# A change to a kernel

A Trainium2 kernel in Tile. Each change is traced through the code before it is run; then its result is given, and at the end why.

## The inputs

From the reference program:

~~~python
D_MODEL = 1024
BATCH = 1
SEQ = 256
DEPTH = 2
N_MIXERS = 2
N_META = 16
D_FF = 2816
CONV_WIDTH = 3
HEAD_DIM = 64
V_DIM = 2 * HEAD_DIM
N_HEADS = D_MODEL // (2 * HEAD_DIM)
ROT_DIM = HEAD_DIM // 4
ROPE_THETA = 500000.0
Q_BLOCK = 128
FRONT_PAD = Q_BLOCK - N_META
N_CONV_LAYERS = (DEPTH + N_MIXERS - 1) // N_MIXERS
N_ATTN_LAYERS = DEPTH // N_MIXERS
NORM_EPS = 1e-6
SUBLN_EPS = 1e-5
NEG_INF = -1e30
HGRN_HEADS = 4
HGRN_KEY = 128
HGRN_VAL = 128
HGRN_KW = HGRN_HEADS * HGRN_KEY
HGRN_VW = HGRN_HEADS * HGRN_VAL
HGRN_CHUNK = 64
POOL_WINDOWS = (2, 4, 8, 16)
POOL_GROUP = 128
POOL_WIDTH = POOL_GROUP * len(POOL_WINDOWS)
FOX_HEADS = 16
FOX_HEAD_DIM = 64
FOX_WIDTH = FOX_HEADS * FOX_HEAD_DIM
FOX_BLOCK = 128
EVEN_IN = 2 * HGRN_KW + 2 * HGRN_VW + 2 * POOL_WIDTH
EVEN_MIX = HGRN_VW + POOL_WIDTH
ODD_IN = 4 * FOX_WIDTH + FOX_HEADS
N_EVEN = (DEPTH + 1) // 2
N_ODD = DEPTH // 2
EPS = 1e-6
_drawn_inputs = setup_inputs
def setup_inputs(seed=0):
    out = dict(first_inputs(seed))
    for name, value in second_inputs(seed + 1).items():
        if name != "x":
            out[name + "_2"] = value
    return out
def setup_inputs(seed=0):
    import zlib
    import numpy as np
    out = dict(_drawn_inputs(seed))
    spreads = {}
    factors = {'attn_subln_g': 4.893,
     'ln_ffn2': 3.231,
     'norm_g_2': 5.641,
     'ada_b_2': 5.787,
     'hgrn_lb_2': 8.0,
     'hgrn_onorm_g_2': 8.0,
     'pool_scale_2': 8.0,
     'fox_b_f_2': 4.202,
     'fox_qnorm_g_2': 8.0,
     'fox_knorm_g_2': 8.0}
    for name, (base, spread) in spreads.items():
        noise = np.random.default_rng([zlib.crc32(name.encode()), seed]).standard_normal(out[name].shape)
        drawn = base * np.exp(spread * noise) if base else spread * noise
        out[name] = __import__('jax').numpy.asarray(drawn.astype(out[name].dtype))
    for name, factor in factors.items():
        out[name] = (out[name] * factor).astype(out[name].dtype)
    return out
~~~

## The kernel

This version passes the check below. Parts that the changes do not touch are left out, as marked.

~~~python
import math
from collections import deque
from contextlib import ExitStack
import numpy as np
import concourse.bass as bass
import concourse.tile as tile
from concourse import mybir
F32 = mybir.dt.float32
F32R = mybir.dt.float32r
BF16 = mybir.dt.bfloat16
U32 = mybir.dt.uint32
AF = mybir.ActivationFunctionType
ARS = AF.Abs_reciprocal_sqrt
ALU = mybir.AluOpType
AX = mybir.AxisListType
P = 128
D = 1024
KT = D // P
NMETA = 16
T = 272
TX = 256
DFF = 2816
FT = DFF // P
SUB = 16
UNIT = 8
NCHUNK = 201
NUNIT = 401
NH = 6
NL = 5
ROW = 320
XCOL, HCOL = 16, 0
WARM_SUMS, WARM_NORM, WARM_START = 4, 14, 24
LAMBDA_INIT = 0.8 - 0.6 * math.exp(-0.3)
LEVELS = (1, 2, 4, 8, 16, 32, 64)
WINDOWS = (2, 4, 8, 16)
class Cols:
    def __init__(self):
        self.at, self.n = {}, 0
    def add(self, name, n):
        self.at[name] = (self.n, self.n + n)
        self.n += n
CV = Cols()
# ... lines 43 to 61 left out
CT = Cols()
# ... lines 63 to 70 left out
    def put(name, v):
        c, o = (CT, t) if name in CT.at else (CT2, t2)
        a, b = c.at[name]
        o[: v.shape[0], a:b] = v.reshape(v.shape[0], -1)
# ... lines 75 to 93 left out
        same = p[:, None] // (2 * m) == p[None, :] // (2 * m)
# ... lines 95 to 100 left out
class Weights:
    def __init__(self, nc, pool, src):
        self.nc, self.pool, self.src = nc, pool, src
        self.plan = []
        self.raw, self.h, self.l = {}, {}, {}
        self.c = self.hn = self.ln = 0
    def load(self, parts=(SUB,), between=None):
        t = self.pool.tile([P, SUB * P], F32, tag="raw", name=f"raw{self.c}", bufs=3)
        a = 0
        for n in parts:
            b = a + n * P
            self.nc.sync.dma_start(out=t[:, a:b], in_=self.src[self.c, :, a:b])
            a = b
            if between and (f := between.pop(0)):
                f()
        self.raw[self.c] = t
        self.c += 1
    def chunk(self, c):
        while self.c <= min(c + 1, NCHUNK - 1):
            self.load()
        return self.raw[c]
    def part(self, u):
        w = UNIT * P
        return self.chunk(u // 2)[:, (u % 2) * w : (u % 2 + 1) * w]
    def split(self, uh, ul):
        while self.hn <= min(uh, NUNIT - 1):
            u, self.hn = self.hn, self.hn + 1
            r = self.part(u)
            self.h[u] = self.pool.tile([P, UNIT * P], F32R, tag="wh", name=f"wh{u}", bufs=NH)
            self.nc.scalar.copy(self.h[u], r)
        while self.ln <= min(ul, NUNIT - 1):
            u, self.ln = self.ln, self.ln + 1
            r = self.part(u)
            self.l[u] = self.pool.tile([P, UNIT * P], F32R, tag="wl", name=f"wl{u}", bufs=NL)
            self.nc.vector.tensor_tensor(out=self.l[u], in0=r, in1=self.h[u].bitcast(F32), op=ALU.subtract)
    def ahead(self):
        u = (len(self.plan) - 1) // UNIT
        self.split(u + NH - 1, u + NL - 1)
    def half(self, a):
        if a == 0:
            self.h[0] = self.pool.tile([P, UNIT * P], F32R, tag="wh", name="wh0", bufs=NH)
            self.l[0] = self.pool.tile([P, UNIT * P], F32R, tag="wl", name="wl0", bufs=NL)
            self.hn = self.ln = 1
        s = slice(a * UNIT * P // 2, (a + 1) * UNIT * P // 2)
        r = self.part(0)[:, s]
        self.nc.scalar.copy(self.h[0][:, s], r)
        self.nc.vector.tensor_tensor(out=self.l[0][:, s], in0=r, in1=self.h[0][:, s].bitcast(F32), op=ALU.subtract)
    def take(self, key):
        i = len(self.plan)
        self.plan.append(key)
        u, s = divmod(i, UNIT)
        if s == 0 and u > 0:
            self.split(u + NH - 2, u + NL - 2)
        return self.h[u][:, s * P : (s + 1) * P], self.l[u][:, s * P : (s + 1) * P]
def build(tc, nc, ap, stop=99):
    V, A, G, PE, S = nc.vector, nc.scalar, nc.gpsimd, nc.tensor, nc.sync
    mult, add, sub = ALU.mult, ALU.add, ALU.subtract
    def stt(out, a, s, b, op0, op1, **k):
        V.scalar_tensor_tensor(out=out, in0=a, scalar=s, in1=b, op0=op0, op1=op1, **k)
    def tt(e, out, a, b, op):
        e.tensor_tensor(out=out, in0=a, in1=b, op=op)
    def ts(e, out, a, s1, op0, s2=None, op1=None):
        if op1 is None:
            e.tensor_scalar(out=out, in0=a, scalar1=s1, scalar2=None, op0=op0)
        else:
            e.tensor_scalar(out=out, in0=a, scalar1=s1, scalar2=s2, op0=op0, op1=op1)
    sets = {AF.Silu: "silu_and_others", AF.Sigmoid: "sigmoid_and_others", AF.Exp: "natural_log_exp_and_others", AF.Ln: "natural_log_exp_and_others", ARS: "abs_reciprocal_sqrt_and_small"}
    loaded = [None]
    def table(f):
        if f in sets and loaded[0] != sets[f]:
            loaded[0] = sets[f]
            A.preload_act_table_set(sets[f])
    def act(out, a, f, **k):
        table(f)
        A.activation(out=out, in_=a, func=f, **k)
    glob = tc.tile_pool(name="glob", bufs=1)
    psp = tc.tile_pool(name="psum", bufs=4, space=bass.MemoryType.PSUM)
    with glob as gp, psp as ps, tc.tile_pool(name="tmp", bufs=2) as tp, tc.manual_schedule():
        def acc(tag="acc"):
            return ps.tile([P, 512], F32, tag=tag, name=tag)
        block1 = ExitStack()
        bp = block1.enter_context(tc.tile_pool(name="block1", bufs=1))
        def tmp(tag, n=T, dt=F32, bufs=2, pool=None):
            return (pool or tp).tile([P, n], dt, tag=tag, name=tag, bufs=bufs)
        cv = gp.tile([P, CV.n], F32, name="cv")
        ct = gp.tile([P, CT.n], F32, name="ct")
        H = gp.tile([P, KT, T], F32, name="H")
        xparts = [gp.tile([P, KT * ROW], F32R, name=n) for n in ("xh", "xl")]
        def rows(t, a, n, w=ROW):
            return t.rearrange("p (k t) -> p k t", t=w)[:, :, a : a + n]
        xh = xl = None
        def place_x(n):
            nonlocal xh, xl
            if n == T:
                xh, xl = (rows(t, XCOL, T) for t in xparts)
            else:
                xh, xl = (t[:, XCOL : XCOL + KT * n].rearrange("p (k t) -> p k t", t=n) for t in xparts)
        place_x(T)
        fs = bp.tile([P, KT, T], F32, name="fs")
        W = Weights(nc, gp, ap["wst"])
# ... lines 201 to 207 left out
        W.load()
        def cvc(name, j=0, n=1):
            a = CV.at[name][0] + j
            return cv[:, a : a + n]
        def ctc(name, a=0, n=None):
            lo, hi = CT.at[name]
            return ct[:, lo + a : (hi if n is None else lo + a + n)]
        ones, ident = ctc("ones"), ctc("ident")
        V.memset(ones, 1.0)
        sm = gp.tile([P, 16], F32, name="sm")
# ... lines 218 to 221 left out
        eps6, eps5, epsD, _, least = (sm[:, i : i + 1] for i in range(5))
        half = gp.tile([P, 4 * KT], F32, name="half")
        for n, (i, w) in enumerate(((0, "ffn1"), (0, "ffn2"), (1, "ffn1"), (1, "ffn2"))):
            ts(V, half[:, n * KT : (n + 1) * KT], cvc(f"{w}{i}1", 0, KT), 0.5, mult)
        mod = gp.tile([P, 2, 24], F32, name="mod")
        idle = gp.tile([P, 256], BF16, name="idle")
        G.memset(idle, 0.0)
        def warm(n):
            if n:
                p = acc("m")
                for _ in range(n):
                    PE.matmul(p[:, :256], idle[:, :P], idle, start=True, stop=True)
        def mm3(out, w, a, b, start, stop):
            PE.matmul(out, w[0], a, start=start, stop=False)
            PE.matmul(out, w[0], b, start=False, stop=False)
            PE.matmul(out, w[1], a, start=False, stop=stop)
        def ada(dp):
            cond = dp.tile([P, D], F32, name="cond")
# ... lines 240 to 244 left out
            def load(i):
                if i < len(steps):
                    raws[i] = dp.tile([P, D], F32, tag="aw", name="aw", bufs=2)
                    S.dma_start(out=raws[i], in_=ap["ada"][steps[i]])
# ... lines 249 to 261 left out
        identb, trib = gp.tile([P, P], BF16, name="identb"), gp.tile([P, P], BF16, name="trib")
        lam, lt = gp.tile([P, 4], F32, name="lam"), tmp("bt", bufs=3)[:, :64]
        lbt = gp.tile([P, 6, 4], F32, name="lbt")
# ... lines 265 to 288 left out
        def root(out, src, dim, epscol, direct):
            if direct:
                act(out, src, ARS, scale=1.0 / dim, bias=epscol)
            else:
                act(out, src, AF.Ln, scale=1.0 / dim, bias=epscol)
                act(out, out, AF.Exp, scale=-0.5)
# ... lines 295 to 311 left out
        def rstd(*a, **k):
            g = rstd_stages(*a, **k)
            while True:
                try:
                    next(g)
                except StopIteration as e:
                    return e.value
        class Stats:
            def __init__(self, n):
                self.n, self.k, self.last = n, 0, None
                self.sacc = tmp("sacc")[:, :n]
            def add(self, src, last=False):
                if self.k == 0:
                    act(self.sacc, src, AF.Square)
                else:
                    sq = tmp("sq", bufs=3)[:, : self.n]
                    act(sq, src, AF.Square)
                    if last:
                        self.last = sq
                    else:
                        tt(G, self.sacc, self.sacc, sq, add)
                self.k += 1
            def sums(self):
                pm = acc("m")[:, : self.n]
                PE.matmul(pm, ones, self.sacc, start=True, stop=self.last is None)
                if self.last is not None:
                    PE.matmul(pm, ones, self.last, start=False, stop=True)
                return pm
        def post_tile(st, p, k, tok, gpost):
            st.add(p, k == KT - 1)
            act(fs[:, k, tok], p, AF.Copy, scale=gpost[:, k : k + 1])
# ... lines 343 to 369 left out
            def update(k):
                h = H[:, k, tok]
                if st is not None:
                    t = tmp("bt", bufs=3)[:, :n]
                    stt(t, fs[:, k, tok], -16.0, r, mult, mult)
                    tt(V, h, h, t, add)
                return h
            def low(k):
                if first and k == 0:
                    tt(G, xl[:, 0, dst], x0, xh[:, 0, dst].bitcast(F32), sub)
                else:
                    stt(xl[:, k, dst], H[:, k, tok], gpre[:, k : k + 1], xh[:, k, dst].bitcast(F32), mult, sub)
# ... lines 382 to 396 left out
            def final():
                if not last and not prologue:
                    low(KT - 1)
                if first:
                    pre.add(update(0))
# ... lines 402 to 409 left out
        def pre_rstd(pre, n, direct=False):
            return rstd(pre.sums(), n, D, 1e-6, eps6, tag="rpre", direct=direct)
        active = []
        def slot():
            for g in list(active):
                if next(g, 1) == 1:
                    active.remove(g)
        def dense(keys, rhs, n, tag="acc"):
            p = acc(tag)[:, :n]
            for k, key in enumerate(keys):
                a, b = rhs(k)
                mm3(p, W.take(key), a, b, k == 0, k == len(keys) - 1)
                if k == 3 and active:
                    slot()
            return p
# ... lines 425 to 445 left out
        def xrhs(tok):
            return lambda k: (xh[:, k, tok], xl[:, k, tok])
        def ready_rhs(oh, ol, ready):
            def rhs(k):
                while k not in ready:
                    slot()
                return oh[:, k], ol[:, k]
            return rhs
        side = deque()
        def side_step():
            if side:
                try:
                    next(side[0])
                except StopIteration:
                    side.popleft()
        def ffn(i, name, tok, pre, gpost, between=None):
            n = tok.stop - tok.start
            with tc.tile_pool(name="ffn", bufs=1) as fp:
                w = n if n == TX else ROW
                hh, hl = (rows(fp.tile([P, FT * w], F32R, name=m), HCOL, n, w) for m in ("hh", "hl"))
# ... lines 466 to 469 left out
                def part1(j, pg, pu):
                    t1 = tmp("f1", pool=bp)[:, :n]
                    tt(V, t1, pg, r, mult)
                    s = tmp("f2", pool=bp)[:, :n]
                    act(s, t1, AF.Silu)
                    tt(G, s, s, r, mult)
                    state[j] = (s, pu)
                def part2(j):
                    s, pu = state.pop(j)
                    hid = tmp("f3", pool=bp)[:, :n]
                    tt(V, hid, s, pu, mult)
                    act(hh[:, j], hid, AF.Copy)
                    tt(V, hl[:, j], hid, hh[:, j].bitcast(F32), sub)
                def norm():
                    nonlocal r
                    r = pre_rstd(pre, n, True)
# ... lines 486 to 523 left out
                return st
        def out_proj(wname, rhs, n, finish, order=None, mid=None, ahead=True, tags=("acc",) * 4):
            keys = lambda m: [(wname, 0, k, m) for k in range(KT)]
            for m, p in enumerate(dense_group([keys(m) for m in range(4)], rhs, n, order, tags)):
                finish(m, p)
            for m in range(4, KT):
                p = dense(keys(m), rhs, n)
                if m == KT - 2 and mid:
                    table(mid)
                if m == KT - 1 and ahead:
                    W.ahead()
                finish(m, p)
        def conv(pre):
            tok = slice(0, T)
            with tc.tile_pool(name="conv", bufs=1) as cp:
                oh, ol = (rows(cp.tile([P, KT * ROW], F32R, name=m), 0, T) for m in ("oh", "ol"))
                ub = [cp.tile([P, T + 2], F32, name=f"ub{j}") for j in range(2)]
# ... lines 541 to 544 left out
                def evac(j, pb, pc, px):
                    t1 = tmp("f1", pool=bp)
                    tt(V, t1, pc, r, mult)
                    t2 = tmp("f2", pool=bp)
                    tt(V, t2, t1, px, mult)
                    u = ub[j % 2]
                    tt(G, u[:, 2:], t2, r, mult)
                    br = tmp("f3", pool=bp)
                    tt(V, br, pb, r, mult)
                    yield
                    y = tmp("cy", pool=cp)
                    ts(V, y, u[:, 2:], cvc("convw2", j), mult)
                    stt(y, u[:, 1 : T + 1], cvc("convw1", j), y, mult, add)
                    stt(y, u[:, 0:T], cvc("convw0", j), y, mult, add)
                    m = tmp("cm", pool=cp)
                    tt(G, m, br, y, mult)
                    yield
                    yield
                    act(oh[:, j], m, AF.Copy)
                    yield
                    tt(V, ol[:, j], m, oh[:, j].bitcast(F32), sub)
                def start(*a):
                    g = evac(*a)
                    next(g)
                    active.append(g)
                r = None
                def norm():
                    nonlocal r
                    r = pre_rstd(pre, T, True)
# ... lines 574 to 591 left out
        def diff_attention(pre):
            full, tok = slice(0, T), slice(NMETA, T)
            with tc.tile_pool(name="attn", bufs=1) as cp:
                oh = cp.tile([P, KT, TX], F32R, name="aoh")
                ol = cp.tile([P, KT, TX], F32R, name="aol")
                C = cp.tile([P, T], F32, name="ropec")
                Sn = cp.tile([P, T], F32, name="ropes")
                swap = [i + 8 if i < 8 else i - 8 if i < 16 else i for i in range(32)]
                def raw(p, n, tag):
                    t = cp.tile([P, n], F32, tag=tag + "0", name=tag + "0", bufs=2)
                    act(t, p, AF.Copy)
                    return t
                qz = [[cp.tile([P, TX], F32, name=f"qz{b}{c}") for c in range(2)] for b in range(2)]
                am2 = [cp.tile([P, 2 * P], F32, name=f"atm{b}") for b in range(3)]
                vm2 = [cp.tile([P, P], F32, name=f"vtm{b}") for b in range(3)]
# ... lines 607 to 611 left out
                def rope(t, tk, n, tag, e=G, halves=None):
                    sh = tmp("sh", pool=cp)[:, :n]
                    V.stream_shuffle(out=sh, in_=t, mask=swap)
                    out = cp.tile([P, n], F32, tag=tag + "2", name=tag + "2", bufs=2)
# ... lines 616 to 625 left out
                def values(h, v):
# ... lines 627 to 634 left out
                    vt = cp.tile([P, 2 * P], F32, tag="vt", name="vt", bufs=3)
# ... lines 636 to 641 left out
                def key(h, k0):
                    yield
                    ks[h] = rope(k0, full, T, "k")
                def head(h, q0):
# ... lines 646 to 652 left out
                    ex0 = cp.tile([P, 2, 144], F32, tag="ex0", name="ex0", bufs=2)
                    ex1 = cp.tile([P, 2, T], F32, tag="ex1", name="ex1", bufs=2)
                    st4 = cp.tile([P, 12], F32, tag="st4", name="st4", bufs=2)
# ... lines 656 to 665 left out
                    ts(V, st4[:, 0:4], st4[:, 0:4], 0.125, mult)
                    if not fast:
                        yield
                    for i, (tl, c, sc) in enumerate(views):
                        act((ex0 if tl == 0 else ex1)[:, c], sc, AF.Exp, bias=st4[:, i : i + 1], scale=0.125, accum_out=st4[:, 4 + i : 5 + i])
                    if not fast:
                        yield
                    V.reciprocal(out=st4[:, 8:12], in_=st4[:, 4:8])
                    ab = []
                    for tl, ex in ((0, ex0), (1, ex1)):
                        tt(V, st4[:, 9 + 2 * tl : 10 + 2 * tl], st4[:, 9 + 2 * tl : 10 + 2 * tl], nlam, mult)
                        ts(V, ex[:, 0], ex[:, 0], st4[:, 8 + 2 * tl : 9 + 2 * tl], mult)
                        stt(ex[:, 0], ex[:, 1], st4[:, 9 + 2 * tl : 10 + 2 * tl], ex[:, 0], mult, add)
                        ab.append(ex[:, 0])
                    yield
# ... lines 681 to 689 left out
                    at = cp.tile([P, 3 * P], F32, tag="at", name="at", bufs=3)
# ... lines 691 to 694 left out
                    if h < KT - 2:
                        yield
                    while h not in vts:
                        yield
                    vt = vts[h]
# ... lines 700 to 703 left out
                    sq = cp.tile([P, TX], F32, tag="osq", name="osq", bufs=1)
                    act(sq, po, AF.Square)
                    o = cp.tile([P, TX], F32, tag="o", name="o", bufs=2)
# ... lines 707 to 710 left out
                    if fast:
                        rn = rstd(pn, TX, P, 1e-5, eps5)
                    else:
                        rn = rstd(pn, TX, P, 1e-5, eps5, newton=G)
                        yield
                        if h < KT - 2:
                            yield
                    stt(o, o, sg, rn, mult, mult)
                    act(oh[:, h], o, AF.Copy)
                    if not fast:
                        yield
                    tt(V, ol[:, h], o, oh[:, h].bitcast(F32), sub)
                    ready.add(h)
                ready = set()
# ... lines 725 to 727 left out
                def value(h, p):
                    v = cp.tile([P, T], F32, tag="v", name="v", bufs=2)
                    tt(V, v, p, r, mult)
                    active.append(values(h, v))
                r = None
                def norm():
                    nonlocal r
                    r = pre_rstd(pre, T)
# ... lines 736 to 762 left out
                st = Stats(TX)
                out_proj("attn_w_o", ready_rhs(oh, ol, ready), TX, lambda m, p: post_tile(st, p, m, tok, cvc("mix11", 0, KT)), mid=ARS, tags=("acc", "acc", "acc", "m"))
                assert not active
                return st
        tok2, cols2, N2 = slice(NMETA, T), slice(2, 2 + TX), 2 + TX
        x2 = lambda k: (xh[:, k, :N2], xl[:, k, :N2])
        A2 = gp.tile([P, 2, KT], F32, name="A2")
        sh2 = gp.tile([P, KT, 2], F32, name="sh2")
        def modulation(l):
            stt(A2[:, l], mod[:, l, KT : 2 * KT], 1.0, cvc(f"ng{l}", 0, KT), add, mult)
            V.tensor_copy(sh2, mod[:, l, :KT].unsqueeze(2).to_broadcast([P, KT, 2]))
            act(xh[:, :, 0:2], sh2, AF.Copy)
            tt(V, xl[:, :, 0:2], sh2, xh[:, :, 0:2].bitcast(F32), sub)
        evp = [None]
        def scaled(p, r):
            cc = tmp("cc", 1, bufs=6)
            V.tensor_copy(cc, p[:, 0:1])
            t = tmp("ev", TX, bufs=3, pool=evp[0])
            tt(V, t, p[:, cols2], r, mult)
            return t, cc
        def evac(p, r, use):
            t, cc = scaled(p, r)
            def later():
                yield
                use(t, cc)
            g = later()
            next(g)
            active.append(g)
        def even_mixer(pre):
            with tc.tile_pool(name="even", bufs=1) as cp:
                evp[0] = cp
                inner = ExitStack()
                hp = inner.enter_context(tc.tile_pool(name="hgrn", bufs=1))
                new = lambda name, *shape, dt=F32, **k: cp.tile([P, *shape], dt, name=name, **k)
                newh = lambda name, *shape, dt=F32, **k: hp.tile([P, *shape], dt, name=name, **k)
                lev = newh("lev", len(LEVELS), P)
                cnt = new("cnt", 4, TX)
                pw = new("pw", 4, P)
                a, b = CT2.at["lev"]
                S.dma_start(out=lev, in_=ap["ctab2"][:, a:b])
                a, b = CT2.at["cnt"]
                S.dma_start(out=cnt, in_=ap["ctab2"][:, a:b])
                S.dma_start(out=pw, in_=ap["poolw"])
                both = new("eo", 32 + 2 * KT * TX, dt=F32R)[:, 32:].rearrange("p (s k t) -> p s k t", s=2, t=TX)
                oh, ol = both[:, 0], both[:, 1]
                ready = set()
                sga, sgb = new("sga", 4, TX), new("sgb", 4, TX)
                cum, q = newh("cum", 4, TX), newh("hq", 4, TX)
                ck = newh("ck", 4, TX)
                vt = new("hvt", 4, 2, P)
                pm = new("hpm", 4, 2, P)
                pc = new("hpc", 4, P)
                pads = [new(f"pad{i}", 16 + TX) for i in range(4)]
                for t in pads:
                    G.memset(t[:, :16], 0.0)
# ... lines 818 to 824 left out
                done = {"diagonal": 0, "q": 0, "levels": 0, "v": 0, "norms": 0}
                silu, raw = set(), []
                def split_o(k, o):
                    act(oh[:, k], o, AF.Copy)
                    yield
                    tt(V, ol[:, k], o, oh[:, k].bitcast(F32), sub)
                    ready.add(k)
                def pooled(j, pads, e):
                    yield
                    w, a = 1, 0
                    while w < WINDOWS[j]:
                        b = 1 if a != 1 else 2
                        tt(e, pads[b][:, 16:], pads[a][:, 16:], pads[a][:, 16 - w : 16 - w + TX], add)
                        a, w = b, 2 * w
                    t = new("pl", TX, tag="pl", bufs=3)
                    tt(e, t, pads[a][:, 16:], cnt[:, j], mult)
                    tt(e, t, t, pads[0][:, 16:], sub)
                    for _ in range(4):
                        yield
                    while (5, j) not in silu:
                        yield
                    pp = acc("m")[:, :TX]
                    PE.matmul(pp, pw[:, j], t, start=True, stop=True)
                    yield
                    stt(t, pp, cvc("pscale", j), sgb[:, j], mult, mult)
                    yield
                    yield from split_o(4 + j, t)
                cumf = flat(cum)
                todo = (1, 2, 4, 8, 16, 32, 64, 128)
                def gates():
                    yield
                    for h in range(4):
                        act(cum[:, h], cum[:, h], AF.Identity, scale=oml[:, h : h + 1], bias=lb[:, h : h + 1])
                    ts(V, cum, cum, 2.0**-63, ALU.max, 1.0, ALU.min)
                    yield
                    ts(V, kk, cum, -1.0, mult, 1.0, add)
                    act(cum, cum, AF.Ln)
                    act(ck, kk, AF.Ln, bias=least)
                    yield
                    V.tensor_tensor_scan(out=cumf, data0=reset, data1=cumf, initial=0.0, op0=mult, op1=add)
                    tt(V, ck, cum, ck, sub)
                    yield
                    for i, m in enumerate(todo):
                        while i - done["levels"] >= 4 or i == 3 and not done["diagonal"]:
                            yield
                        active.append(level(m))
                        if i == 0:
                            active.append(diagonal())
                        yield
                    while done["levels"] < len(todo) or done["v"] < 4:
                        yield
                    inner.close()
                    hp2 = inner.enter_context(tc.tile_pool(name="hgrn_out", bufs=1))
                    for h in (0, 2):
                        active.append(heads(h, hp2))
                        yield
                        yield
                def level(m):
                    x = newh("hx", 4, TX, tag="hx", bufs=4)
                    v4 = lambda t: t.rearrange("p h (b two m) -> p (h b) two m", two=2, m=m)
                    if m <= 32:
                        c, k, xv = v4(cum), v4(ck), v4(x)
                        mid = c[:, :, 0, m - 1 : m].to_broadcast([P, 4 * TX // (2 * m), m])
                        tt(G, xv[:, :, 0], mid, k[:, :, 0], sub)
                        tt(V, xv[:, :, 1], c[:, :, 1], mid, sub)
                        yield
                        act(x, x, AF.Exp)
                    else:
                        part = lambda t, i, n=1: t[:, :, 64 * i : 64 * (i + n)]
                        last = lambda i: cum[:, :, 64 * i + 63 : 64 * i + 64].to_broadcast([P, 4, 64])
                        if m == 64:
                            for i in (0, 2):
                                tt(G, part(x, i), last(i), part(ck, i), sub)
                            yield
                            for i in range(2):
                                act(v4(x)[:, :, i], v4(cum)[:, :, 1] if i else v4(x)[:, :, 0], AF.Exp)
                        else:
                            s01 = newh("s01", 4, 1)
                            tt(G, s01, last(0)[:, :, 0:1], last(1)[:, :, 0:1], add)
                            tt(G, part(x, 0), s01.to_broadcast([P, 4, 64]), part(ck, 0), sub)
                            tt(G, part(x, 1), last(1), part(ck, 1), sub)
                            tt(V, part(x, 3), part(cum, 3), last(2), add)
                            yield
                            act(part(x, 2), part(cum, 2), AF.Exp)
                            act(part(x, 3), part(x, 3), AF.Exp)
                            act(part(x, 0, 2), part(x, 0, 2), AF.Exp)
                    yield
                    while done["q"] < 4:
                        yield
                    tt(V, v4(x)[:, :, 1], v4(x)[:, :, 1], v4(q)[:, :, 1], mult)
                    yield
                    yield
                    if m == 1:
                        yield
                    if m == 128:
                        p = acc("m")
                        for h in range(4):
                            PE.matmul(p[:, h * P : (h + 1) * P], x[:, h, :P], x[:, h, P:], start=True, stop=True)
                        act(pc.rearrange("p h t -> p (h t)"), p, AF.Copy)
                    else:
                        while not done["diagonal"]:
                            yield
                        mask = lev[:, LEVELS.index(m)].bitcast(U32).unsqueeze(1).to_broadcast([P, 4, P])
                        for hh in range(2):
                            if hh:
                                yield
                            out, pv = scores(hh, x, x)
                            V.copy_predicated(out, mask, pv)
                    done["levels"] += 1
                def scores(hh, a, b):
                    p = acc("m")
                    for i in range(4):
                        h, s = 2 * hh + i // 2, slice(i % 2 * P, (i % 2 + 1) * P)
                        PE.matmul(p[:, i * P : (i + 1) * P], a[:, h, s], b[:, h, s], start=True, stop=True)
                    return pm[:, 2 * hh : 2 * hh + 2].rearrange("p h c t -> p (h c) t"), p.rearrange("p (i t) -> p i t", t=P)
                def diagonal():
                    while done["q"] < 4:
                        yield
                    yield
                    yield
                    yield
                    for hh in range(2):
                        out, pv = scores(hh, kk, q)
                        tt(V, out, pv, ident.unsqueeze(1).to_broadcast([P, 4, P]), mult)
                    done["diagonal"] = 1
                def values(h, it):
                    yield
                    yield
                    pt = acc("m")
                    for c in range(2):
                        PE.transpose(pt[:, c * P : (c + 1) * P], it[:, c * P : (c + 1) * P], ident)
                    act(vt[:, h].rearrange("p c t -> p (c t)"), pt[:, :TX], AF.Copy)
                    done["v"] += 1
                def gating():
                    while raw:
                        part, h = raw.pop(0)
                        t = (sga if part == 3 else sgb)[:, h]
                        act(t, t, AF.Silu)
                        silu.add((part, h))
                        yield
                def heads(h0, hp2):
                    po = acc("m")
                    for i in range(2):
                        h, c = h0 + i, i * TX
                        PE.matmul(po[:, c : c + P], vt[:, h, 0], pm[:, h, 0], start=True, stop=True)
                        PE.matmul(po[:, c + P : c + TX], vt[:, h, 0], pc[:, h], start=True, stop=False)
                        PE.matmul(po[:, c + P : c + TX], vt[:, h, 1], pm[:, h, 1], start=False, stop=True)
                    sq = hp2.tile([P, 2 * TX], F32, tag="hsq", name="hsq", bufs=2)
                    act(sq, po, AF.Square)
                    o = hp2.tile([P, 2 * TX], F32, tag="ho", name="ho", bufs=2)
                    act(o, po, AF.Copy)
                    yield
                    pn = acc("m")
                    PE.matmul(pn, ones, sq, start=True, stop=True)
                    yield
                    g = rstd_stages(pn, 2 * TX, P, 1e-6, eps6, newton=G, pool=hp2)
                    next(g)
                    done["norms"] += 1
                    if h0:
                        active.append(gating())
                    yield
                    rn = yield from g
                    yield
                    yield
                    yield
                    yield
                    for i in range(2):
                        h, v = h0 + i, o[:, i * TX : (i + 1) * TX]
                        stt(v, v, cvc("onorm", h), rn[:, i * TX : (i + 1) * TX], mult, mult)
                    while (3, h0 + 1) not in silu:
                        yield
                    yield
                    for i in range(2):
                        h, v = h0 + i, o[:, i * TX : (i + 1) * TX]
                        tt(G, v, v, sga[:, h], mult)
                    yield
                    yield
                    yield
                    for i in range(2):
                        yield from split_o(h0 + i, o[:, i * TX : (i + 1) * TX])
                def use(part, h, t, cc):
                    if part == 0:
                        act(q[:, h], t, AF.Identity, bias=cc)
                        done["q"] += 1
                    elif part == 2:
                        it = tmp("sq", bufs=3)[:, :TX]
                        act(it, t, AF.Identity, bias=cc)
                        active.append(values(h, it))
                    elif part == 4:
                        act(pads[h % 2][0][:, 16:], t, AF.Identity, bias=cc)
                        active.append(pooled(h, pads[h % 2], G))
                    else:
                        late = done["norms"] == 2
                        act((sga if part == 3 else sgb)[:, h], t, AF.Silu if late else AF.Identity, bias=cc)
                        silu.add((part, h)) if late else raw.append((part, h))
                r = None
                def norm():
                    nonlocal r
                    r = pre_rstd(pre, TX, True)
                fs4 = dense_group([keys(j) for j in (4, 5, 6, 7)], x2, N2)
                norm()
                for h in range(4):
                    t, cc = scaled(fs4[h], r)
                    act(cum[:, h], t, AF.Sigmoid, bias=cc)
                early = [dense(keys(j), x2, N2, "m") for j in range(2)]
                active.append(gates())
                for j in (0, 1, 2, 3, 8, 9, 10, 11, 12, 13, 19, 14, 18, 15, 17, 16, 23, 22, 21, 20):
                    p = early.pop(0) if early else dense(keys(j), x2, N2)
                    evac(p, r, lambda t, cc, j=j: use(*divmod(j, 4), t, cc))
                    slot()
                pre = Stats(TX)
                modulation(1)
                def low(m):
                    stt(xl[:, m, cols2], H[:, m, tok2], A2[:, 1, m : m + 1], xh[:, m, cols2].bitcast(F32), mult, sub)
                def finish(m, p):
                    table(AF.Ln)
                    h = H[:, m, tok2]
                    stt(h, p, mod[:, 0, 2 * KT + m : 2 * KT + m + 1], h, mult, add)
                    if stop > 6:
                        g = A2[:, 1, m : m + 1]
                        if m:
                            low(m - 1)
                        act(xh[:, m, cols2], h, AF.Copy, scale=g)
                        pre.add(h)
                        if m == KT - 1:
                            low(m)
                out_proj("even_w_out_2", ready_rhs(oh, ol, ready), TX, finish, ahead=False, tags=("acc", "acc", "acc", "m"))
                assert not active
                inner.close()
                return pre
        def odd_mixer(pre):
            with tc.tile_pool(name="odd", bufs=1) as cp:
                evp[0] = cp
                new = lambda name, *shape, dt=F32, **k: cp.tile([P, *shape], dt, name=name, **k)
                both = new("oo", 32 + 2 * KT * TX, dt=F32R)[:, 32:].rearrange("p (s k t) -> p s k t", s=2, t=TX)
                oh, ol = both[:, 0], both[:, 1]
                ready = set()
                sg = new("osg", KT, TX)
                sel = new("sel", 16, dt=F32R)
                tt(G, sel, ident[:, 0:16], ident[:, 32:48], add)
                qz = [[new(f"oqz{b}{i}", TX) for i in range(2)] for b in range(2)]
                for b in range(2):
                    G.memset(qz[b][0][64:], 0.0)
                    G.memset(qz[b][1][:64], 0.0)
                row = lambda name, n=TX, dt=F32: cp.tile([16, n], dt, name=name)
# ... lines 1070 to 1072 left out
                nc2 = cp.tile([P, 384], F32R, name="nc2")
                G.memset(nc2.bitcast(F32), 0.0)
                nch, ncl = nc2[:16], nc2[32:48]
                cq = new("cq", 2, 16)
                blk = ctc("blk")
                def log_forget(t, cc):
                    act(cc[:16], cc[:16], AF.Identity, bias=cvc("bf")[:16])
                    act(z, t[:16], AF.Identity, bias=cc[:16])
                    yield
                    stt(mn, z, -1.0, z, mult, ALU.min)
                    yield
                    act(e, mn, AF.Exp)
# ... lines 1085 to 1089 left out
                    yield
                    stt(e, u, -1.0, e, add, sub)
                    stt(z, z, 0.0, mn, ALU.min, sub)
                    tt(V, z, z, e, add)
                    V.tensor_tensor_scan(out=cf, data0=on, data1=z, initial=0.0, op0=mult, op1=add)
# ... lines 1095 to 1102 left out
                    for dst, src in ((slice(0, P), cf[:, :P]), (slice(P, 3 * P), cf)):
                        stt(ncl[:, dst], src, -1.0, nch[:, dst].bitcast(F32), mult, sub)
                    V.tensor_copy(cq.rearrange("p c h -> p (c h)"), p[:, :32])
                    for j in range(KT):
                        while j >= done[0]:
                            yield
                        act(sg[:, j], sg[:, j], AF.Silu, bias=cg[:, j : j + 1])
# ... lines 1110 to 1112 left out
                done = [0, 0]
                cg = new("cg", KT)
                vts = {}
                def values(j, v):
                    yield
                    pt = acc("m")
                    for c in range(2):
                        PE.transpose(pt[:, c * P : (c + 1) * P], v[:, c * P : (c + 1) * P], ident)
                    vt = new("fvt", 2, P, tag="fvt", bufs=3)
                    act(vt.rearrange("p c t -> p (c t)"), pt[:, :TX], AF.Copy)
                    yield
                    vts[j] = vt
                def pair(j, qk, sq):
                    last = j == KT - 1
                    yield
                    while not done[1]:
                        yield
                    pn = acc("m")
# ... lines 1131 to 1139 left out
                    for i in range(2):
                        d = slice(64 * i, 64 * i + 64)
                        stt(qz[j % 2][i][d], qk[d, 0], qg8[d], w[d, :TX], mult, mult)
                    stt(qk[:, 1], qk[:, 1], cvc("kg"), w[:, TX:], mult, mult)
                    yield
                    yield
                    work = []
                    for i in range(2):
# ... lines 1148 to 1154 left out
                        PE.matmul(sc[:, 2 * P :], identb, trib, start=False, stop=True)
                        ex = new("ex", 3 * P, tag="ex", bufs=4)
                        st = new("fst", 6, tag="fst", bufs=4)
                        V.tensor_reduce(out=st[:, 0:1], in_=sc[:, :P], axis=AX.X, op=ALU.max, negate=True)
                        V.tensor_reduce(out=st[:, 1:2], in_=sc[:, P:], axis=AX.X, op=ALU.max, negate=True)
                        tt(V, st[:, 0:2], st[:, 0:2], cq[:, :, h], sub)
                        tt(V, st[:, 0:2], st[:, 0:2], cq[:, :, h], add)
                        work.append((sc, ex, st))
# ... lines 1163 to 1178 left out
                    for sc, ex, st in work:
                        pe = acc("m")
                        for c in range(3):
                            PE.transpose(pe[:, c * P : (c + 1) * P], ex[:, c * P : (c + 1) * P], ident)
                        et = new("et", 3 * P, tag="et", bufs=4)
                        act(et, pe[:, : 3 * P], AF.Copy)
                        ets.append(et)
                    while j not in vts:
                        yield
                    yield
                    vt = vts[j]
                    po = acc("m")[:, :TX]
                    for c in range(2):
                        for i, et in enumerate(ets):
                            d = slice(64 * i, 64 * i + 64)
                            PE.matmul(po[d, c * P :], vt[:, c, d], et[:, 2 * P :] if c else et[:, : 2 * P], start=c == 0, stop=c == 1)
                    o = new("fo", TX, tag="fo", bufs=2)
                    tt(V, o, po, sg[:, j], mult)
                    yield
                    act(oh[:, j], o, AF.Copy)
                    if not last:
                        yield
                    tt(V, ol[:, j], o, oh[:, j].bitcast(F32), sub)
                    ready.add(j)
                keys = lambda j: [("odd_w_in_2", 0, k, j) for k in range(KT)]
# ... lines 1204 to 1216 left out
                def value(j):
                    def use(t, cc):
                        v = new("fv", TX, tag="fv", bufs=2)
                        act(v, t, AF.Identity, bias=cc)
                        active.append(values(j, v))
                    evac(dense(keys(2 * KT + j), x2, N2), r, use)
                    slot()
                for j in range(KT):
                    qk = new("qk", 2, TX, tag="qk", bufs=3)
                    sq = new("fsq", 2, TX, tag="fsq", bufs=2)
                    def use(t, cc, part, qk=qk, sq=sq):
                        act(sq[:, part], t, AF.Square, bias=cc)
                        act(qk[:, part], t, AF.Identity, bias=cc)
# ... lines 1230 to 1236 left out
                def finish(m, p):
                    h = H[:, m, tok2]
                    stt(h, p, mod[:, 1, 2 * KT + m : 2 * KT + m + 1], h, mult, add)
                    S.dma_start(out=ap["out"][:, m], in_=h)
                out_proj("odd_w_out_2", ready_rhs(oh, ol, ready), TX, finish)
                assert not active
        full, tok = slice(0, T), slice(NMETA, T)
        side.append(ada(bp))
# ... lines 1245 to 1292 left out
    def put(name, v):
        a, b = CV.at[name]
        cvec[: v.shape[0], a:b] = v
# ... lines 1296 to 1324 left out
def pack_weights(x, plan):
    names = sorted({(k[0], k[1]) for k in plan})
    tiles = {}
    for n, i in names:
        w = np.asarray(x[n])[i]
        if w.shape[1] % P:
            w = np.pad(w, ((0, 0), (0, P - w.shape[1] % P)))
        tiles[n, i] = w.reshape(w.shape[0] // P, P, w.shape[1] // P, P)
    wst = np.zeros((NCHUNK, P, SUB, P), np.float32)
    for i, (n, l, k, m) in enumerate(plan):
        wst[i // SUB, :, i % SUB] = tiles[n, l][k, :, m]
    return wst.reshape(NCHUNK, P, SUB * P)
def program(stop=99):
    import concourse.bacc as bacc
    nc = bacc.Bacc("TRN2", target_bir_lowering=False, num_devices=1)
    shapes = {
        "xT": (P, KT, T),
        "cvec": (P, CV.n),
        "ctab": (P, CT.n - P),
        "ctab2": (P, CT2.n),
        "ada": (2, 24, P, D),
        "crep": (P, D),
        "poolw": (P, 4, P),
        "wst": (NCHUNK, P, SUB * P),
    }
    ap = {n: nc.dram_tensor(n, s, F32, kind="ExternalInput").ap() for n, s in shapes.items()}
    ap["out"] = nc.dram_tensor("out", (P, KT, TX), F32, kind="ExternalOutput").ap()
    with tile.TileContext(nc) as tc:
        plan = build(tc, nc, ap, stop)
    return nc, plan
def kernel(**inputs):
    from concourse.bass_utils import run_bass_kernel_spmd
    nc, plan = program()
    arrays = pack_inputs(inputs)
    arrays["wst"] = pack_weights(inputs, plan)
    r = run_bass_kernel_spmd(nc, [arrays], core_ids=[0])
    o = r.results[0]["out"]
    return np.ascontiguousarray(o.transpose(2, 1, 0).reshape(1, TX, D))
~~~

## The check

Each version is built for the chip and then run in the instruction-level simulator with its race detector on. The run must end, and the outputs must be finite and agree with the reference within bounds. A version can fail by a data race, a semaphore race, a deadlock, NaN or inf, wrong values, a read of memory that it has not written, or a refusal by the build. The simulator fills memory that was never written with NaN and refuses most reads of bytes that still belong to an earlier tile. Tile gives a tile its slot at its first write; tiles of one tag take their slots in the order in which the code first writes them, while other ready work may be reordered; a deadlock over slots is found when the kernel is built.

## Change 1, to the kernel above

~~~diff
--- before.py
+++ after.py
@@ -836,7 +836,7 @@
                         b = 1 if a != 1 else 2
                         tt(e, pads[b][:, 16:], pads[a][:, 16:], pads[a][:, 16 - w : 16 - w + TX], add)
                         a, w = b, 2 * w
-                    t = new("pl", TX, tag="pl", bufs=3)
+                    t = new("pl", TX, tag="pl", bufs=4)
                     tt(e, t, pads[a][:, 16:], cnt[:, j], mult)
                     tt(e, t, t, pads[0][:, 16:], sub)
                     for _ in range(4):
@@ -878,14 +878,13 @@
                     for h in (0, 2):
                         active.append(heads(h, hp2))
                         yield
-                        yield
                 def level(m):
                     x = newh("hx", 4, TX, tag="hx", bufs=4)
                     v4 = lambda t: t.rearrange("p h (b two m) -> p (h b) two m", two=2, m=m)
                     if m <= 32:
                         c, k, xv = v4(cum), v4(ck), v4(x)
                         mid = c[:, :, 0, m - 1 : m].to_broadcast([P, 4 * TX // (2 * m), m])
-                        tt(G, xv[:, :, 0], mid, k[:, :, 0], sub)
+                        tt(V, xv[:, :, 0], mid, k[:, :, 0], sub)
                         tt(V, xv[:, :, 1], c[:, :, 1], mid, sub)
                         yield
                         act(x, x, AF.Exp)
@@ -914,7 +913,8 @@
                     tt(V, v4(x)[:, :, 1], v4(x)[:, :, 1], v4(q)[:, :, 1], mult)
                     yield
                     yield
-                    if m == 1:
+                    if m <= 8:
+                        yield
                         yield
                     if m == 128:
                         p = acc("m")
@@ -940,9 +940,8 @@
                 def diagonal():
                     while done["q"] < 4:
                         yield
-                    yield
-                    yield
-                    yield
+                    for _ in range(4):
+                        yield
                     for hh in range(2):
                         out, pv = scores(hh, kk, q)
                         tt(V, out, pv, ident.unsqueeze(1).to_broadcast([P, 4, P]), mult)
@@ -985,20 +984,14 @@
                     yield
                     rn = yield from g
                     yield
-                    yield
-                    yield
-                    yield
+                    while (3, h0 + 1) not in silu:
+                        yield
                     for i in range(2):
                         h, v = h0 + i, o[:, i * TX : (i + 1) * TX]
-                        stt(v, v, cvc("onorm", h), rn[:, i * TX : (i + 1) * TX], mult, mult)
-                    while (3, h0 + 1) not in silu:
-                        yield
-                    yield
-                    for i in range(2):
-                        h, v = h0 + i, o[:, i * TX : (i + 1) * TX]
-                        tt(G, v, v, sga[:, h], mult)
-                    yield
-                    yield
+                        stt(v, v, cvc("onorm", h), sga[:, h], mult, mult)
+                    yield
+                    yield
+                    tt(V, o, o, rn, mult)
                     yield
                     for i in range(2):
                         yield from split_o(h0 + i, o[:, i * TX : (i + 1) * TX])
@@ -1028,7 +1021,7 @@
                     act(cum[:, h], t, AF.Sigmoid, bias=cc)
                 early = [dense(keys(j), x2, N2, "m") for j in range(2)]
                 active.append(gates())
-                for j in (0, 1, 2, 3, 8, 9, 10, 11, 12, 13, 19, 14, 18, 15, 17, 16, 23, 22, 21, 20):
+                for j in (0, 1, 2, 3, 8, 9, 10, 11, 19, 12, 18, 13, 17, 14, 16, 15, 23, 22, 21, 20):
                     p = early.pop(0) if early else dense(keys(j), x2, N2)
                     evac(p, r, lambda t, cc, j=j: use(*divmod(j, 4), t, cc))
                     slot()
~~~

### Trace

1. The hunks in order:
 - `pooled`: tag "pl" goes from 3 buffers to 4, [P,256] F32, 1 KiB more per partition.
 - `gates`: one `yield` fewer between `heads(0)` and `heads(2)`.
 - `level`: for m <= 32 the first half of `x` is now subtracted on VectorE, not GpSimd.
 - `level`: two extra yields for m <= 8 instead of one for m == 1. This delays scores into tag "m" and holds "hx" (4 buffers) longer.
 - `diagonal`: four yields instead of three.
 - `heads`: `o` is multiplied by onorm and `sga` first, on VectorE, and by `rn` later over all 512 columns. Yields move, and the `(3, h0 + 1)` wait moves earlier.
 - Key order: from the ninth key on it is 19, 12, 18, 13, 17, 14, 16, 15, then 23 to 20.
 - Partly left out: `dense_group`, `rstd_stages`, and the lines that regroup `pads` and define `kk`; nothing is guessed about them.

2. Clock. `slot()` runs once after every key, and once inside `dense` at `k == 3`. The first two keys come from `early`, so they give slots 1 and 2. Key index n >= 2 gives slots 2n-1 and 2n. A key's `use` runs at slot 2n, because `evac` appends `later` just before `slot()`.

3. `gates`: slot 1 reaches the first yield, slot 2 the clamps, slot 3 the Ln pair, slot 4 the scan. Slot 5 appends `level(1)` and `diagonal`; slot 6 appends `level(2)`; slot 7 appends `level(4)`. The fourth q (index 3) arrives at slot 6. `diagonal` has already checked `q` in that slot, so it passes at slot 7 and finishes at slot 11 after four yields.

4. Can a "hx" tile be taken over while its level still reads it? `level(1)` starts at slot 6, multiplies by q at 8, scores at 12 and 13, and increments at 13. `level(2)` ends at 14 and `level(4)` at 15. `gates` runs first in the list: at i = 3 it sees the diagonal at slot 12 and appends `level(8)`, which runs slots 13 to 20. At i = 4 the test `i - done["levels"] >= 4` holds at 13 and clears at 14, so `level(16)` writes its tile at 15, after `level(1)` ended at 13. `level(32)` writes at 16, against 14; `level(64)` at 17, against 15.

5. The last trip is the delicate one, since `level(16)` is shorter and could satisfy the count in place of `level(8)`. `level(16)` runs 15 to 20 and `level(8)` ends at 20 as well. i = 7 needs four completions, so `gates` passes at 21 and `level(128)` first writes at 22. `level(8)` issued its last read at 20, so the completion order does no harm.

6. Does a `copy_predicated` come before the diagonal product that fills `pm`? `while not done["diagonal"]` still guards it, and slot 12 follows slot 11. `level(128)` ends at slot 26. The fourth `values` (used at slot 14) transposes at 17, so `done["v"]` is 4 by then. At slot 27 `inner.close()` runs, after the last reads of `x`, `cum` and `q` were issued.

7. VectorE subtraction: `mid`, `k` and the output are SBUF F32 tiles starting at partition 0, so the Trainium skill's VectorE page on inputs starting in different quadrants raises no hang here. `cum` and `ck` come from earlier instructions whose dependences Tile tracks. Both halves of `x` are written before the Exp.

8. `heads(0)` starts at slot 28: po and o at 28, pn at 29, `next(g)` at 30. `heads(2)` is one slot behind: 29, 30, 31. So norms becomes 2 at 31 and `gating` first runs at 32.

9. Can `heads` multiply by an `sga` half that has not had Silu? The wait names only `h0 + 1`. Keys 12, 13, 14, 15 have indices 9, 11, 13, 15, used at slots 18, 22, 26, 30, all before slot 31. All four therefore go to `raw` in order, and `gating` pops (3,0) at 32, (3,1) at 33, (3,2) at 34, (3,3) at 35. Membership of (3,1) implies (3,0), and (3,3) implies (3,2). The FIFO settles it whatever the length of `rstd_stages`.

10. `pooled`: the four part-4 uses are at slots 16, 20, 24, 28, and the "pl" writes at 18, 22, 26, 30. The (5, j) gates come from keys 23 to 20 at slots 32, 34, 36, 38, all late by `done["norms"] == 2`. pp is made at 33, 35, 37, 39. The first "pl" tile is still in use at 30, when the fourth is written; `bufs=4` gives each its own slot. Three would have met a live tile. `pads[h % 2][0]` for h = 3 is written at 16, read at 18 and rewritten at 24; for h = 2, written at 20, read at 22, rewritten at 28.

11. PSUM tag "m" has four banks. From slot 28: po0, po2, pn0, pn2, then pp at 33, 35, 37, 39. Each po is evacuated in the step that fills it, each pp one slot later, and pn is handed to `rstd_stages` one slot later. pn0's bank returns only at the fourth later allocation, slot 37. In `out_proj` a group holds one "m" bank, and of the printed generators only the pp of slot 39 remains to allocate, so no cycle appears.

12. New arithmetic in `heads`: `stt(v, v, cvc("onorm", h), sga[:, h], mult, mult)` has a [P,1] scalar and two [P,256] operands. `tt(V, o, o, rn, mult)` is [P,512]; the removed code sliced `rn` up to 512 columns. The product is the same up to fp32 rounding. `split_o` reads `o` only after it. "ho" and "hsq" have two buffers for two calls.

13. Could the second `rstd_stages` take over the first call's `rn` or scratch, now that the calls are one slot apart? Its tiles are in unprinted lines. The old calls were two slots apart while the first `rn` was read at least four slots after its generator ended, so the two result tiles already overlapped in time. Scratch lifetimes inside the generator remain unseen, so a small doubt stays.

14. Termination: `ready_rhs` calls `slot()` until each k is ready. Each `heads` waits only for `gating`, and `pooled` only for keys already evacuated. `ready.add` is the last act of each generator, so `assert not active` holds. `plan` follows the new key order, and `pack_weights` packs from it. The space total cannot be formed; growth is 1 KiB.

15. Forecast: a pass. The riskiest new access is `heads` reading `sga[:, h]` earlier, closed by the `(3, h0 + 1)` wait with FIFO `raw`. Next is "hx" reuse by `level(128)`, closed by slot 20 against 22. The remaining doubt is scratch inside `rstd_stages`.

Verdict before the run: it passes the check (chance of passing: 84 in 100).

### Result

The version passed the check. It also gave the right result on a Trainium2 chip.

## Why change 1 passed

A near version deadlocked:

~~~text
DeadlockException: Deadlock detected!
Tile pl_13732 (needed by I-13733, InstTensorTensor from kernel.py::161) is waiting for a slot of tag 'pl' (without tag= or offset=, a tile's tag is its name) of pool 'even' (bufs=3); all of that tag's slots are held by pl_13405, pl_13530, pl_13621.
Tile rs1_13760 (needed by I-13763, InstActivation from kernel.py::175) is waiting for a slot of tag 'rs1' (without tag= or offset=, a tile's tag is its name) of pool 'hgrn_out' (bufs=1); all of that tag's slots are held by rs1_13723.
[cut]
~~~

From that version to this one:

~~~diff
--- before.py
+++ after.py
@@ -837,5 +837,5 @@
                         tt(e, pads[b][:, 16:], pads[a][:, 16:], pads[a][:, 16 - w : 16 - w + TX], add)
                         a, w = b, 2 * w
-                    t = new("pl", TX, tag="pl", bufs=3)
+                    t = new("pl", TX, tag="pl", bufs=4)
                     tt(e, t, pads[a][:, 16:], cnt[:, j], mult)
                     tt(e, t, t, pads[0][:, 16:], sub)
~~~

The place most easily broken is the fourth "pl" tile. Keys 19, 18, 17, 16 have indices 8, 10, 12, 14, so their `use` runs at slots 16, 20, 24, 28 and `tt(e, t, pads[a][:, 16:], cnt[:, j], mult)` first writes "pl" at 18, 22, 26, 30. The first tile is read until its `split_o` subtraction at slot 36, because `while (5, j) not in silu` opens only after key 23 at slot 32. Four tiles are therefore live at slot 30, and `bufs=4` gives each a slot.

The near version differs only in `bufs=3`. Its message names `pl_13732` waiting while `pl_13405`, `pl_13530` and `pl_13621` hold the slots, and `rs1_13760` waiting on `rs1_13723`. Likely, the fourth write blocks GpSimd. The first `heads` call's `newton=G` work queues behind it and keeps "rs1". The second call's activation I-13763 then blocks ScalarE ahead of key 23's Silu, on which the first "pl" release depends.

The rule comes from the message and the stated slot behaviour: when all of its tag's slots are held, a first write waits until an earlier tile of its tag is released. The body of `rstd_stages` is not printed, so the "rs1" link is inferred.

The trace in hindsight. The decision lies in step 10: "The first "pl" tile is still in use at 30" and "Three would have met a live tile", which the near run confirms.

Step 11 is false where it says "pn0's bank returns only at the fourth later allocation, slot 37". At slot 29 `heads(0)` runs before `heads(2)`, so the order is po0, pn0, po2, pn2, and the fourth allocation after pn0 is the pp of slot 35. The closure stands, since pn0 is handed on at slot 30.

Step 13 rested on unprinted `rstd_stages`. The message shows its "rs1" tag with one buffer, and the pass settles that doubt for the simulator and, by the correct chip result, for the chip run.

To carry over. When a reordering of interleaved generators moves first writes of a tagged tile ahead of the event that releases earlier ones, count the live tiles at each first write against `bufs`, and see which in-order engine queue the waiting write would block.
